# A change to a kernel

A Trainium2 kernel in raw Bass. Each change is traced through the code before it is run; then its result is given, and at the end why.

## The inputs

From the reference program:

~~~python
D_MODEL = 1024
BATCH = 1
SEQ = 512
DEPTH = 4
N_MIXERS = 3
N_NSA = (DEPTH + 2) // 3
N_SGU = (DEPTH + 1) // 3
N_POOL = DEPTH // 3
RMS_EPS = 1e-6
LN_EPS = 1e-5
NEG_INF = -1e30
FORCE_SCORE = 1e9
NSA_HEADS = 16
NSA_KV_GROUPS = 4
NSA_HPG = NSA_HEADS // NSA_KV_GROUPS
NSA_HEAD_DIM = D_MODEL // NSA_HEADS
CMP_BLOCK = 32
CMP_STRIDE = 16
CMP_HIDDEN = 4 * NSA_HEAD_DIM
SEL_BLOCK = 64
SEL_TOPN = 16
WINDOW = 512
NSA_QBLOCK = 64
NSA_IN = NSA_HEADS * NSA_HEAD_DIM + 6 * NSA_KV_GROUPS * NSA_HEAD_DIM + 3 * NSA_HEADS
ROPE_THETA = 500000.0
ROPE_DIM = NSA_HEAD_DIM // 4
SGU_GROUPS = 8
SGU_WIDTH = D_MODEL
SGU_GROUP_DIM = SGU_WIDTH // SGU_GROUPS
SGU_CHUNK = 128
POOL_WINDOWS = (2, 4, 8, 16)
POOL_GROUPS = len(POOL_WINDOWS)
POOL_WIDTH = D_MODEL
POOL_GROUP_DIM = POOL_WIDTH // POOL_GROUPS
FFN_HIDDEN = -(-8 * D_MODEL // (3 * 256)) * 256
kernel_name = 'hybrid_nsa_gmlp_pool_swiglu_trunk'
~~~

The reference program's inputs, by name, type and shape:

~~~text
x: float32 [1, 512, 1024]
positions: int32 [1, 512]
mix_norm: float32 [4, 1024]
ffn_norm: float32 [4, 1024]
final_norm: float32 [1024]
nsa_w_in: float32 [2, 1024, 2608]
nsa_cmp_pos_k: float32 [2, 32, 64]
nsa_cmp_k_w1: float32 [2, 2048, 256]
nsa_cmp_k_w2: float32 [2, 256, 64]
nsa_cmp_pos_v: float32 [2, 32, 64]
nsa_cmp_v_w1: float32 [2, 2048, 256]
nsa_cmp_v_w2: float32 [2, 256, 64]
nsa_w_out: float32 [2, 1024, 1024]
sgu_w_in: float32 [1, 1024, 2048]
sgu_ln_g: float32 [1, 1024]
sgu_ln_b: float32 [1, 1024]
sgu_w_s: float32 [1, 8, 128, 128]
sgu_b_s: float32 [1, 8, 128]
sgu_w_out: float32 [1, 1024, 1024]
pool_w_in: float32 [1, 1024, 1024]
pool_w_grp: float32 [1, 4, 256, 256]
pool_scale: float32 [1, 1024]
pool_w_out: float32 [1, 1024, 1024]
ffn_w_gate_up: float32 [4, 1024, 5632]
ffn_w_down: float32 [4, 2816, 1024]
~~~

## The kernel

This version passes the check below. Parts that the changes do not touch are left out, as marked.

~~~python
from contextlib import ExitStack
import numpy as np
import concourse.bass as bass
from concourse import mybir
F32 = mybir.dt.float32
F32R = mybir.dt.float32r
BF16 = mybir.dt.bfloat16
I32 = mybir.dt.int32
ALU = mybir.AluOpType
ACT = mybir.ActivationFunctionType
AX = mybir.AxisListType
P = 128
S = 512
D = 1024
MT = D // P
TT = S // P
HEADS, GROUPS, DH = 16, 4, 64
NCMP = 32
# ... lines 19 to 21 left out
RING = 4
RAW = 2
AHEAD = RING - 1
KCW = S + 16
POOL_PAD = 16
RMS_EPS, LN_EPS, NEG = 1e-6, 1e-5, -1e30
# ... lines 28 to 31 left out
(VC, KC, KS, KWIN, MIXED, GATE, W2, V, NSA_OUT) = (0, 2, 4, 6, 8, 24, 25, 26, 30)
# ... lines 33 to 37 left out
KEY_DMAS = 32
# ... lines 39 to 55 left out
PAR_COLS = _at
GATES = 3 * HEADS
CON = {"ident": 0, "causal": P, "tril": P + S, "cmask": 2 * P + S, "halves": 2 * P + S + TT * P,
       "end": 2 * P + S + TT * P + GATES}
CON_COLS = CON["end"]
class Plan:
    def __init__(self, mixers):
        self.mixers = mixers
        self.mix, self.ffn, self.nsa = [], [], []
        b = a = 0
        for kind, _ in mixers:
# ... lines 67 to 81 left out
        return sum(1 for c in self.plain if c < self.ffn[l])
    def plain_use(self, b):
        return sum(1 for c in self.plain if c <= b and c % RING == b % RING)
    def out_block(self, l):
        kind = self.mixers[l][0]
        return self.mix[l] + {"nsa": NSA_OUT, "sgu": SGU_OUT, "pool": POOL_OUT}[kind]
# ... lines 88 to 90 left out
    def norm_blocks(self, n):
        return self.out_block(n // 2) if n % 2 else self.part_block(n // 2 - 1, 2)[1]
ITEMS = GROUPS * TT
# ... lines 94 to 100 stand in the diff
        n = HEADS_PER_PACK[t_of(i)]
        out += [(i, 0, 1)] + [(i, r, n) for r in range(1, 9, n)]
# ... lines 103 to 123 stand in the diff
        return [(br, r // 2 + j) for j in range(2) for br in range(2)]
    return [((r + k - 1) // 4, (r + k - 1) % 4) for k in range(n)]
# ... lines 126 to 135 stand in the diff
    plan = Plan(mixers)
    ctx = ExitStack()
    with ctx:
        home = {}
        def sb(name, shape, dt):
            t = ctx.enter_context(nc.sbuf_tensor(name, shape, dt))
            home[name] = nc.sbuf_base - 4 * int(np.prod(shape[1:]))
            return t
        def over(name, shape, base, at, dt=F32):
            return nc.alloc_sbuf_tensor_at(name, shape, dt, offset=home[base] + 4 * at)
        def sem(name):
            return ctx.enter_context(nc.semaphore(name))
        x = sb("x", [P, MT, S], F32)
        xs_hi = sb("xs_hi", [P, MT, S], F32R)
        xs_lo = sb("xs_lo", [P, MT, S], F32R)
# ... lines 151 to 155 left out
        mix_hi = sb("mix_hi", [P, MT, S], F32R)
        mix_lo = sb("mix_lo", [P, MT, S], F32R)
# ... lines 158 to 160 left out
        vstat = sb("vstat", [P, S], F32)
        work = sb("work", [P, 2, S], F32)
        work2 = sb("work2", [P, 2, S], F32)
        rope = sb("rope", [P, 2, S], F32)
        vbd_all = sb("vbd_all", [P, GROUPS, 4, VW], F32)
        vcf = sb("vcf", [P, DH], F32)
# ... lines 167 to 172 stand in the diff
        causal_b = sb("causal_b", [P, S], BF16)
# ... lines 174 to 180 stand in the diff
        ncols = sb("ncols", [P, 2, 2 * TT], F32)
        lstd = sb("lstd", [P, 4, TT], F32)
        attn = over("attn", [P, MT, S], "xs_lo", 0)
        branch = over("branch", [P, 4, 4 * DH], "xs_hi", 4 * S)
# ... lines 185 to 188 left out
        xg = over("xg", [P, MT, S], "xs_hi", 0)
        bank = [ctx.enter_context(nc.psum_tensor(f"bank{i}", [P, S], F32)) for i in range(4)]
        pair = ctx.enter_context(nc.psum_tensor("bank45", [P, 2, S], F32))
# ... lines 192 to 201 stand in the diff
        key_lo = hid_lo[:, :, :].rearrange("p (r g) t -> p r g t", r=2)
        stage_hi, stage_lo = mix_hi[:, 0:4, :], mix_hi[:, 4:8, :]
        kc2 = big[:, :].rearrange("p (v g t) -> p v g t", v=2, g=GROUPS)
        qf = big[:, 0:MT * S].rearrange("p (m t) -> p m t", m=MT)
# ... lines 206 to 212 left out
        con = big[:, 0:CON_COLS]
# ... lines 214 to 218 left out
        def f32(ap):
            return ap.bitcast(F32)
# ... lines 221 to 235 left out
        block_done = sem("block_done")
# ... lines 237 to 250 left out
        kc_rows, stage_hi_ready, stage_lo_ready, key_full = (sem(n) for n in (
            "kc_rows", "stage_hi_ready", "stage_lo_ready", "key_full"))
        kc_pad = sem("kc_pad")
        cm_full, ch_full, ch_turned, ch_ready = (sem(n) for n in (
            "cm_full", "ch_full", "ch_turned", "ch_ready"))
        kcmp_hi, vcmp_full = sem("kcmp_hi"), sem("vcmp_full")
        vbd_zero, vbd_ready, val_ones, val_done = (sem(n) for n in (
            "vbd_zero", "vbd_ready", "val_ones", "val_done"))
        gate_turned, gate_ready, gate_masked = sem("gate_turned"), sem("gate_ready"), sem("gate_masked")
# ... lines 260 to 266 stand in the diff
        v_gelu, ln_step, ln_var, ln_std, vn_ready, row_sums = (sem(n) for n in (
            "v_gelu", "ln_step", "ln_var", "ln_std", "vn_ready", "row_sums"))
        ws_masked, bias_ready, u_gelu, mixed, sv_ready, mix_full, mix_hi_ready, mix_lo_ready = (
            sem(n) for n in ("ws_masked", "bias_ready", "u_gelu", "mixed", "sv_ready", "mix_full",
                             "mix_hi_ready", "mix_lo_ready"))
        pool_step, d_full, d_hi, d_lo, grp_done, y_hi, y_lo, z_pad = (sem(n) for n in (
            "pool_step", "d_full", "d_hi", "d_lo", "grp_done", "y_hi", "y_lo", "z_pad"))
        last_square, most_squares, xg_ready, x_turned, y_act, y_dve = (sem(n) for n in (
            "last_square", "most_squares", "xg_ready", "x_turned", "y_act", "y_dve"))
# ... lines 276 to 285 stand in the diff
        def rows_to(n):
            return sum(1 for k in rows if k <= n)
        def cols_to(n):
            return sum(1 for k in range(n + 1) if k not in rows)
        rows = [n for n in range(plan.norms - 1) if n % 2 or mixers[n // 2][0] == "sgu"]
# ... lines 291 to 294 left out
        def wait_past(eng, sem_, value):
            if not (type(value) is int and value <= 0):
                eng.wait_ge(sem_, value)
# ... lines 298 to 310 left out
        block = ctx.enter_context(nc.Block())
        @block.sync
        def _(sp):
# ... lines 314 to 350 left out
        def _(gp):
# ... lines 352 to 364 left out
            def nsa(l, a):
                for c in range(8):
                    v, k0 = c // 4, 4 * (c % 4)
                    gp.wait_ge(kc_rows, 16 * a + 8 * (v + 1))
                    rows = bass.AP(tensor=big, offset=v * GROUPS * KCW + 2 * k0,
                                   ap=[[2 * GROUPS * KCW, P], [2, 4], [KCW, GROUPS], [16, NCMP]])
                    at = PAR["pos"] + 32 * plan.mixers[l][1] + 16 * v + k0
                    bias = bass.AP(tensor=par, offset=at, ap=[[PAR_COLS, P], [1, 4], [0, GROUPS], [0, NCMP]])
                    nc.gpsimd.tensor_tensor(cm[:, v, bass.ts(c % 4, S)].rearrange("p (k g n) -> p k g n", k=4, g=GROUPS),
                                            rows, bias, ALU.add).then_inc(cm_full, 1)
# ... lines 375 to 384 stand in the diff
                        nc.gpsimd.tensor_copy(vbd_all[NCMP * j:NCMP * (j + 1), g, j, 0:DH],
                                              vcf[NCMP * g:NCMP * (g + 1), :]).then_inc(vbd_ready, 1)
            def columns(n):
                k = cols_of.index(n) + 1
                gp.wait_ge(row_ready, n + 1)
                gp.dma_start(rows_at[k:k + 1, :], rrow[0:1, :]).then_inc(row_saved, 16)
                gp.wait_ge(row_saved, 16 * k)
                gp.dma_start(rcol[:, :, 0], rows_at[k, :].rearrange("(t p) -> p t", p=P),
# ... lines 393 to 406 stand in the diff
                gp.memset(vbd_all[NCMP * j:NCMP * (j + 1), :, j, DH:VW], 1.0).then_inc(vbd_zero, 1)
            gp.wait_ge(vbd_zero, 5)
# ... lines 409 to 419 left out
        def _(act):
# ... lines 421 to 449 left out
            def row(n):
# ... lines 451 to 502 left out
            def nsa(l, a):
                B = plan.mix[l]
                n = norm_of_mixer(l)
                def post(j):
# ... lines 507 to 514 left out
                    for half in range(2):
                        g = 2 * (j % 2) + half
                        src = rt[64 * half:64 * half + 64, :]
# ... lines 518 to 563 left out
                nc.scalar.activation(vcf[:, :], bank[(B + W2) % RING][:, P:P + DH], ACT.Copy).then_inc(vcmp_full, 1)
                act.wait_ge(key_full, 16 * KEY_DMAS * (a + 1))
                for j in range(4):
                    if j == 3:
                        act.wait_ge(gate_turned, a + 1)
                        for t in range(TT):
# ... lines 570 to 579 stand in the diff
                nc.scalar.activation(rope[:, 1, :], work2[:, 0, :], ACT.Sin, scale=col("sign", 0)).then_inc(rope_sin, 1)
                nc.scalar.activation(rope[:, 0, :], tmp[:, 2, :], ACT.Sin).then_inc(rope_sin, 1)
            def queries_high(a, i):
                g, t = i // TT, t_of(i)
                for h in range(2):
# ... lines 585 to 611 stand in the diff
                    nc.scalar.activation(mix_hi[:, 2 * g:2 * g + 2, bass.ts(t, P)],
# ... lines 613 to 623 stand in the diff
                        out_high(i)
            def sgu(l):
                B, n = plan.mix[l], norm_of_mixer(l)
                for half in range(2):
# ... lines 628 to 640 left out
                    for t in range(TT):
                        src = bank[4 + t] if half else bank[(B + t) % RING]
# ... lines 643 to 696 left out
            nc.scalar.activation(ident[:, :], con[:, CON["ident"]:CON["ident"] + P], ACT.Copy).then_inc(con_ready, 1)
# ... lines 698 to 703 stand in the diff
                                 ).then_inc(con_ready, 1)
            nc.scalar.activation(cmask_b[:, :, :].rearrange("p a b -> p (a b)"),
                                 con[:, CON["cmask"]:CON["cmask"] + TT * P], ACT.Copy).then_inc(con_ready, 1)
# ... lines 707 to 730 left out
        def _(dve):
# ... lines 732 to 896 left out
            def nsa(l, a):
# ... lines 898 to 969 left out
                nc.vector.tensor_tensor(kc[:, :, 1, :],
                                        bank[(B + W2) % RING][:, 0:P].rearrange("p (g n) -> p g n", g=GROUPS),
# ... lines 972 to 981 stand in the diff
                        dve.wait_ge(val_done, (TT - 1) * a + t + 1)
                    else:
                        dve.wait_ge(block_done, B + V + 4)
                    nc.vector.tensor_scalar(val[:, t, :, 0:DH],
                                            bank[4 + t][:, :].rearrange("p (b c) -> p b c", c=DH),
                                            rcol[:, t, 0:1], None, ALU.mult).then_inc(taken, 1)
                dve.wait_ge(gate_ready, 4 * (a + 1))
# ... lines 989 to 995 stand in the diff
                for h in range(2):
                    dve.wait_ge(q_hi_ready, 2 * (ITEMS * a + i) + h + 1)
                    nc.vector.scalar_tensor_tensor(
                        out=q_by_half[g][64 - 64 * h:128 - 64 * h, h, :, bass.ts(t, P)],
                        in0=qf[64 * h:64 * h + 64, 2 * g:2 * g + 2, bass.ts(t, P)], scalar=DH ** -0.5,
# ... lines 1001 to 1042 stand in the diff
                    dve.wait_ge(den_step, 4 * (i0 + i) + 2)
                    wait_past(dve, cs_added, i0 + i)
                    nc.vector.tensor_tensor(
                        branch[:, 0:2, :].rearrange("p c (j v) -> p c j v", v=DH), o[:, :, :, 0:DH],
                        d.unsqueeze(3).broadcast_to([P, 2, 4, DH]), ALU.mult).then_inc(cs_scaled, 1)
                def normalize_w(i):
# ... lines 1049 to 1055 stand in the diff
                    dve.wait_ge(den_step, 4 * (i0 + i) + 4)
                    wait_past(dve, osum_ready, i0 + i)
                    nc.vector.tensor_tensor(
                        branch[:, 2, :].rearrange("p (j v) -> p j v", v=DH), o[:, :, 0:DH],
                        d.unsqueeze(2).broadcast_to([P, 4, DH]), ALU.mult).then_inc(w_scaled, 1)
                def out_low(i):
                    g, t = i // TT, t_of(i)
                    tiles = (slice(None), slice(2 * g, 2 * g + 2), bass.ts(t, P))
                    dve.wait_ge(o_hi_ready, i0 + i + 1)
# ... lines 1065 to 1083 stand in the diff
                        out_low(i)
            def sgu(l):
                B, n = plan.mix[l], norm_of_mixer(l)
# ... lines 1087 to 1254 left out
        def _(pe):
            def mm(out_, w, v, start, stop):
                return nc.tensor.matmul(out_, w, v, start=start, stop=stop)
# ... lines 1258 to 1375 left out
            def nsa(l, a):
# ... lines 1377 to 1383 left out
                def rows(k):
                    if k == 2:
                        norm_row(n)
# ... lines 1387 to 1392 left out
                for j in range(MIXED):
                    first = B + j == 0
# ... lines 1395 to 1439 left out
                last.then_inc(block_done, 1)
                def turn_gates():
                    pe.wait_ge(taken, B + V)
                    for t in range(TT):
# ... lines 1444 to 1468 stand in the diff
                            mm(dst[:, bass.ts(j, 2 * NCMP)], q_home[g][:, j, bass.ts(t, P)],
                               kc[:, g, :, :].rearrange("p c n -> p (c n)"), j == 0, False)
                        last = mm(dst[:, 0:2 * P].rearrange("p (j c n) -> p j c n", j=4, c=2)[:, :, 0, :], ident_b[:, :],
# ... lines 1472 to 1516 stand in the diff
                    wait_past(pe, o_lo_ready, i0 + i)
# ... lines 1518 to 1554 stand in the diff
                    out_part(2, 0, 2)
                    pe.wait_ge(o_lo_ready, i0 + ITEMS)
# ... lines 1557 to 1563 stand in the diff
                pe.wait_ge(var_ready, n + 1)
# ... lines 1565 to 1596 left out
            def pool(l):
                B = plan.mix[l]
                n0 = norm_of_mixer(l)
# ... lines 1600 to 1607 left out
                for n in range(MT):
                    m, dst = grouped(l, n)
# ... lines 1610 to 1639 left out
            def turn(k):
                h, t = turned[k]
                pe.wait_ge(xg_ready, 4 * (h + 1))
                if turned_in[k] < RING:
                    pe.wait_ge(taken, plan.blocks - (s_end - turned_in[k]) % RING)
                if turned_in[k] == 5:
                    pe.wait_ge(most_squares, 1)
                if turned_in[k] == 6:
                    pe.wait_ge(var_ready, n + 1)
                for m in range(4):
                    last = nc.tensor.transpose(bank[turned_in[k]][:, bass.ts(m, P)], xg[:, 4 * h + m, bass.ts(t, P)],
                                               ident[:, :])
                last.then_inc(x_turned, 1)
# ... lines 1653 to 1670 left out
    for l, (kind, j) in enumerate(mixers):
# ... lines 1672 to 1696 left out
        both = np.stack([gate, lin], axis=1)
# ... lines 1698 to 1733 left out
    con = np.zeros((P, CON_COLS), np.float32)
# ... lines 1735 to 1748 left out
    plan = Plan(mixers)
# ... lines 1750 to 1765 left out
~~~

## The check

Each version is built for the chip and then run in the instruction-level simulator with its race detector on. The run must end, and the outputs must be finite and agree with the reference within bounds. A version can fail by a data race, a semaphore race, a deadlock, NaN or inf, wrong values, a read of memory that it has not written, or a refusal by the build. The simulator fills memory that was never written with NaN and refuses most reads of bytes that still belong to an earlier tile.

## Change 1, to the kernel above

~~~diff
--- before.py
+++ after.py
@@ -94,7 +94,7 @@
 HEADS_PER_PACK = (4, 2, 1, 1)
 VW = DH + 1
 def t_of(i):
-    return TT - 1 - i % TT
+    return i if i < TT else TT - 1 - i % TT
 def packs_of_layer():
     out = []
     for i in range(ITEMS):
@@ -103,21 +103,38 @@
     return out
 PACKS = packs_of_layer()
 NPACKS = len(PACKS)
-FIRST = [next(p for p, k in enumerate(PACKS) if k[0] == i) for i in range(ITEMS)]
-LAST_S = [max(p for p, k in enumerate(PACKS) if k[0] == i and (k[1] <= 4 or not t_of(i))) for i in range(ITEMS)]
-LAST_IN = [max(p for p in range(NPACKS) if p % 2 == k) for k in range(2)]
-LAST_W = [max(p for p, k in enumerate(PACKS) if k[0] == i) for i in range(ITEMS)]
-UPTO = [sum(1 if PACKS[q][1] == 0 else PACKS[q][2] for q in range(p)) for p in range(NPACKS + 1)]
-TURN, MULT = 2, 3
-SCALE, SUM_T, OUT_T = MULT + 1, MULT + 3, MULT + 4
-Q_HI = 5
-STEPS = NPACKS + OUT_T + 1
-EARLY, LATE = 2, 4
-BY_DVE = [False for _ in PACKS]
-DVE_PACKS = sum(BY_DVE)
-ACT_PACKS = NPACKS - DVE_PACKS
-def rank(p):
-    return sum(1 for k in range(p + 1) if BY_DVE[k] == BY_DVE[p])
+def blocks_of_layer():
+    out = []
+    for i in range(ITEMS):
+        out += [(i, -1, 0)] + [(i, br, kb) for br in range(2) for kb in range(t_of(i) + 1)]
+    return out
+def turns_of_layer():
+    out = []
+    for i in range(ITEMS):
+        mine = [("pack", p) for p in range(NPACKS) if PACKS[p][0] == i]
+        out += mine[:2] + ([("rows", i - 1)] if i else []) + mine[2:]
+    return out + [("rows", ITEMS - 1)]
+def diagonal(b):
+    return BLOCKS[b][1] >= 0 and BLOCKS[b][2] == t_of(BLOCKS[b][0])
+BLOCKS = blocks_of_layer()
+NBLOCKS = len(BLOCKS)
+FIRST_B = [BLOCKS.index((i, -1, 0)) for i in range(ITEMS)]
+LAST_S = [BLOCKS.index((i, 0, t_of(i))) for i in range(ITEMS)]
+LAST_W = [BLOCKS.index((i, 1, t_of(i))) for i in range(ITEMS)]
+TURNS = turns_of_layer()
+HEAD = 4
+def step_of(k):
+    if k < HEAD:
+        return k // 2 - 2
+    return max((k - HEAD) // 2, (4 * (k - 13)) // 5)
+TURNS_AT = {s: [k for k in range(len(TURNS)) if step_of(k) == s] for s in range(-2, NBLOCKS + 1)}
+TURN_OF_PACK = [TURNS.index(("pack", p)) for p in range(NPACKS)]
+TURN_OF_ROWS = [TURNS.index(("rows", i)) for i in range(ITEMS)]
+LAG = 3
+SCALE, SUM_T, OUT_T = LAG + 1, LAG + 3, LAG + 4
+Q_HI = 4
+QUERIES_AT = [step_of(TURN_OF_PACK[next(p for p in range(NPACKS) if PACKS[p][0] == i)]) - Q_HI for i in range(ITEMS)]
+STEPS = NBLOCKS + OUT_T + 1
 def units(p):
     i, r, n = PACKS[p]
     if t_of(i) == 0:
@@ -126,10 +143,10 @@
 def pack_width(p):
     i, r, n = PACKS[p]
     return P if r == 0 else n * P * (t_of(i) + 1)
-def score_bank(l0, p):
-    return (l0 + p % 2) % RING
-def turn_bank(l0, p):
-    return (l0 + 2 + p % 2) % RING
+def score_bank(l0, k):
+    return (l0 + k % 2) % RING
+def turn_bank(l0, b):
+    return (l0 + 2 + b % 2) % RING
 def items_at(s, marks, lag):
     return [i for i in range(ITEMS) if marks[i] + lag == s]
 def build(nc, x_in, positions, stream, params, consts, b_s, out, mixers=MIXERS):
@@ -167,6 +184,7 @@
         par = sb("par", [P, PAR_COLS], F32)
         ident = sb("ident", [P, P], F32)
         tril = sb("tril", [P, P], BF16)
+        allowed = sb("allowed", [P, P], BF16)
         ones = sb("ones", [P, P], F32R)
         halves = sb("halves", [P, GATES], F32)
         ident_b = sb("ident_b", [P, P], BF16)
@@ -174,7 +192,8 @@
         cmask_b = sb("cmask_b", [P, TT, P], BF16)
         kc = sb("kc", [P, GROUPS, 2, NCMP], F32R)
         gates = sb("gates", [P, TT, 3, HEADS], F32)
-        nmax = sb("nmax", [P, 4, 4], F32)
+        nmax_c = sb("nmax_c", [P, 4], F32)
+        prob_c = sb("prob_c", [P, 4, P], F32)
         rden = sb("rden", [P, 3, 4], F32)
         bnst = sb("bnst", [P, TT, 2, 6], F32)
         mv = sb("mv", [P, TT, 2], F32)
@@ -192,10 +211,14 @@
         bank += [pair[:, 0, :], pair[:, 1, :]]
         bank += [ctx.enter_context(nc.psum_tensor(f"bank{i}", [P, S], F32)) for i in (6, 7)]
         tmp = tmp_all[:, 0:4 * S].rearrange("p (k t) -> p k t", k=4)
-        q_home = [mix_hi[:, 4:8, :], mix_hi[:, 4:8, :], xs_hi[:, 0:4, :], xs_hi[:, 0:4, :]]
+        q_home = [mix_hi[:, 4:8, :], mix_lo[:, 4:8, :], xs_hi[:, 0:4, :], xs_hi[:, 0:4, :]]
         q_by_half = [q.rearrange("p (jj h) t -> p h jj t", h=2) for q in q_home]
         val = tmp_all[:, :].rearrange("p (t b c) -> p t b c", t=TT, c=VW)
-        prob, pt = attn[:, 0:4, :], attn[:, 4:8, :]
+        pt = attn[:, 4:8, :]
+        qa = over("qa", [P, 2, S], "xs_lo", 0, F32R)
+        qa_by_half = qa[0:DH, :, :].rearrange("p s (jj h t) -> p s h jj t", jj=2, h=2)
+        unused = over("unused", [P, 2, S], "xs_lo", 2 * S, BF16)
+        nmax = over("nmax", [P, 2, 4, DH], "xs_lo", 3 * S)
         osum = branch[:, 3, :]
         vbd = [vbd_all[:, g, :, :].rearrange("p j v -> p (j v)") for g in range(GROUPS)]
         key_hi = hid_hi[:, :, :].rearrange("p (r g) t -> p r g t", r=2)
@@ -260,7 +283,10 @@
         q_hi_ready, q_lo_ready = sem("q_hi_ready"), sem("q_lo_ready")
         score_ready, max_ready, cmax_ready, prob_ready = (sem(n) for n in (
             "score_ready", "max_ready", "cmax_ready", "prob_ready"))
-        prob_t, pt_act, pt_dve, pv_done = sem("prob_t"), sem("pt_act"), sem("pt_dve"), sem("pv_done")
+        key_pad, allowed_ready, nmax_zero, rows_turned, rows_ready, qa_ready = (sem(n) for n in (
+            "key_pad", "allowed_ready", "nmax_zero", "rows_turned", "rows_ready", "qa_ready"))
+        block_ready, pt_ready, pt_masked, pv_done = (sem(n) for n in (
+            "block_ready", "pt_ready", "pt_masked", "pv_done"))
         den_step, cs_scaled, w_scaled, cs_added, osum_ready = (sem(n) for n in (
             "den_step", "cs_scaled", "w_scaled", "cs_added", "osum_ready"))
         osum_t, o_hi_ready, o_lo_ready = sem("osum_t"), sem("o_hi_ready"), sem("o_lo_ready")
@@ -276,10 +302,12 @@
         s_end = (plan.blocks - 1) % RING
         turned = [(h, t) for h in range(2) for t in range(TT)]
         turned_in = [4, 7, (s_end + 1) % RING, (s_end + 2) % RING, (s_end + 3) % RING, s_end, 5, 6]
-        def wait_copied(eng, a, p):
-            if p >= 0:
-                eng.wait_ge(pt_dve if BY_DVE[p] else pt_act,
-                            a * (DVE_PACKS if BY_DVE[p] else ACT_PACKS) + rank(p))
+        def wait_turn(eng, a, k):
+            kind, n = TURNS[k]
+            if kind == "pack":
+                eng.wait_ge(max_ready, NPACKS * a + n + 1)
+            else:
+                eng.wait_ge(rows_ready, ITEMS * a + n + 1)
         rows_at = nc.dram_tensor("rows_at", (len(mixers), S), F32).ap()
         def norm_steps(n):
             return sum(3 if by_row(k) else 5 for k in range(n))
@@ -375,10 +403,20 @@
                 for j in range(KS, MIXED):
                     for stage, key, ready in ((stage_hi, key_hi, stage_hi_ready), (stage_lo, key_lo, stage_lo_ready)):
                         gp.wait_ge(ready, 4 * a + j - KS + 1)
+                        gp.wait_ge(block_done, plan.mix[l] + MIXED + 2 * (2 * (j - KS) + (stage is stage_lo)) - 2)
                         for half in range(2):
                             for h in range(2):
                                 gp.dma_start(key[64 * h:64 * h + 64, (j - KS) // 2, 2 * (j % 2) + half, :],
                                              stage[64 * half:64 * half + 64, j - KS, :]).then_inc(key_full, 16)
+                gp.wait_ge(key_full, 16 * KEY_DMAS * (a + 1))
+                gp.wait_ge(cm_full, 8 * (a + 1))
+                for row in range(2):
+                    for br in range(2):
+                        if row + br:
+                            gp.wait_ge(key_pad, 4 * a + 2 * row + br)
+                        gp.memset(f32(key_lo[DH + 32 * row:DH + 32 * row + 1, br, :, :].rearrange("p g t -> p (g t)")),
+                                  1.0 if row == br else 0.0).then_inc(key_pad, 1)
+                gp.wait_ge(key_pad, 4 * (a + 1))
                 gp.wait_ge(vcmp_full, a + 1)
                 for g in range(GROUPS):
                     for j in range(4):
@@ -393,14 +431,16 @@
                              allow_slow_non_contiguous=True).then_inc(rcol_full, 16)
                 gp.wait_ge(rcol_full, 16 * k)
             def attention(l, a):
-                for i in range(ITEMS):
-                    e = ITEMS * a + i
-                    gp.wait_ge(cs_scaled, e + 1)
-                    wait_past(gp, osum_t, e)
-                    nc.gpsimd.tensor_tensor(osum, branch[:, 0, :], branch[:, 1, :], ALU.add).then_inc(cs_added, 1)
-                    gp.wait_ge(w_scaled, e + 1)
-                    gp.wait_ge(cs_added, e + 1)
-                    nc.gpsimd.tensor_tensor(osum, osum, branch[:, 2, :], ALU.add).then_inc(osum_ready, 1)
+                i0 = ITEMS * a
+                for s in range(STEPS):
+                    for i in items_at(s, LAST_S, SCALE + 1):
+                        gp.wait_ge(cs_scaled, i0 + i + 1)
+                        wait_past(gp, osum_t, i0 + i)
+                        nc.gpsimd.tensor_tensor(osum, branch[:, 0, :], branch[:, 1, :], ALU.add).then_inc(cs_added, 1)
+                    for i in items_at(s, LAST_W, SCALE + 1):
+                        gp.wait_ge(w_scaled, i0 + i + 1)
+                        gp.wait_ge(cs_added, i0 + i + 1)
+                        nc.gpsimd.tensor_tensor(osum, osum, branch[:, 2, :], ALU.add).then_inc(osum_ready, 1)
             gp.memset(vbd_all[:, :, :, :].rearrange("p g j v -> p (g j v)"), 0.0).then_inc(vbd_zero, 1)
             gp.wait_ge(vbd_zero, 1)
             for j in range(4):
@@ -570,10 +610,10 @@
                             nc.scalar.activation(gates[:, t, :, :].rearrange("p a b -> p (a b)"),
                                                  bank[turn_bank(B + NSA_OUT, 0)][:, P * t:P * t + 3 * HEADS], ACT.Sigmoid,
                                                  scale=rcol[:, t, 0:1]).then_inc(gate_ready, 1)
-                        attention(l, a, 0, EARLY)
+                        attention(l, a, -2, -1)
                     split_after(B + V + j, (B + V + j) % RING)
                     queries_high(a, j)
-                attention(l, a, EARLY, STEPS)
+                attention(l, a, -1, STEPS)
                 out_projection(l)
             def sines():
                 act.wait_ge(rope_step, ROPE_STEPS)
@@ -585,27 +625,31 @@
                     nc.scalar.activation(q_by_half[g][64 * h:64 * h + 64, h, :, bass.ts(t, P)],
                                          qf[64 * h:64 * h + 64, 2 * g:2 * g + 2, bass.ts(t, P)],
                                          ACT.Copy, scale=DH ** -0.5).then_inc(q_hi_ready, 1)
+            def queries_again(a, i):
+                g, t = i // TT, t_of(i)
+                if i > 1:
+                    act.wait_ge(block_ready, NBLOCKS * a + LAST_W[i - 2] + 1)
+                for h in range(2):
+                    nc.scalar.activation(qa_by_half[:, i % 2, h, :, :],
+                                         qf[64 * h:64 * h + 64, 2 * g:2 * g + 2, bass.ts(t, P)],
+                                         ACT.Copy, scale=DH ** -0.5).then_inc(qa_ready, 1)
             def attention(l, a, lo, hi):
-                p0, i0, u0, l0 = NPACKS * a, ITEMS * a, UPTO[NPACKS] * a, plan.out_block(l)
-                def copy_pack(p):
-                    if not BY_DVE[p]:
-                        w = pack_width(p)
-                        act.wait_ge(prob_t, p0 + p + 1)
-                        wait_past(act, pv_done, p0 + p - 3)
-                        nc.scalar.activation(pt[:, p % 4, 0:w], bank[turn_bank(l0, p)][:, 0:w], ACT.Copy
-                                             ).then_inc(pt_act, 1)
+                p0, i0, n0, l0 = NPACKS * a, ITEMS * a, NBLOCKS * a, plan.out_block(l)
+                def rows(i):
+                    queries_again(a, i)
+                    act.wait_ge(rows_turned, i0 + i + 1)
+                    nc.scalar.activation(qa[DH:P, i % 2, :], bank[score_bank(l0, TURN_OF_ROWS[i])][0:DH, :], ACT.Copy
+                                         ).then_inc(rows_ready, 1)
+                def block(b):
+                    w = P if BLOCKS[b][1] < 0 else S
+                    act.wait_ge(block_ready, n0 + b + 1)
+                    wait_past(act, pv_done, n0 + b - 3)
+                    nc.scalar.activation(pt[:, b % 4, 0:w], bank[turn_bank(l0, b)][:, 0:w],
+                                         ACT.Copy if BLOCKS[b][1] < 0 else ACT.Exp).then_inc(pt_ready, 1)
                 def exponents(p):
-                    i, r, n = PACKS[p]
-                    if r == 0:
-                        act.wait_ge(max_ready, u0 + UPTO[p] + 1)
-                        nc.scalar.activation(prob[:, p % 4, 0:P], prob[:, p % 4, 0:P], ACT.Exp).then_inc(prob_ready, 1)
-                    else:
-                        w = P * (t_of(i) + 1)
-                        for j in range(n):
-                            sc = prob[:, p % 4, bass.ts(j, w)]
-                            act.wait_ge(max_ready, u0 + UPTO[p] + j + 1)
-                            nc.scalar.activation(sc, sc, ACT.Exp, bias=nmax[:, p % 4, j:j + 1], scale=-1.0
-                                                 ).then_inc(prob_ready, 1)
+                    i = PACKS[p][0]
+                    act.wait_ge(max_ready, p0 + p + 1)
+                    nc.scalar.activation(prob_c[:, i % 4, :], prob_c[:, i % 4, :], ACT.Exp).then_inc(prob_ready, 1)
                 def out_high(i):
                     g, t = i // TT, t_of(i)
                     act.wait_ge(osum_t, i0 + i + 1)
@@ -613,11 +657,17 @@
                                          bank[7][:, 0:2 * P].rearrange("p (m q) -> p m q", m=2), ACT.Copy
                                          ).then_inc(o_hi_ready, 1)
                 for s in range(lo, hi):
-                    if 0 <= s - TURN < NPACKS:
-                        copy_pack(s - TURN)
-                    if s < NPACKS:
-                        exponents(s)
-                    for i in items_at(s, FIRST, -Q_HI):
+                    for k in TURNS_AT.get(s, []):
+                        if TURNS[k][0] == "rows":
+                            rows(TURNS[k][1])
+                    if 0 <= s < NBLOCKS:
+                        block(s)
+                    for k in TURNS_AT.get(s - 1, []):
+                        if TURNS[k][0] == "pack" and PACKS[TURNS[k][1]][1] == 0:
+                            exponents(TURNS[k][1])
+                    for i in items_at(s, QUERIES_AT, 0):
+                        if i >= 3 * TT:
+                            act.wait_ge(block_ready, n0 + LAST_W[i - TT] + 1)
                         if i >= TT:
                             queries_high(a, i)
                     for i in items_at(s, LAST_W, OUT_T):
@@ -698,6 +748,8 @@
             nc.scalar.activation(halves[:, :], con[:, CON["halves"]:CON["halves"] + GATES], ACT.Copy
                                  ).then_inc(con_ready, 1)
             nc.scalar.activation(tril[:, :], con[:, CON["tril"]:CON["tril"] + P], ACT.Copy).then_inc(con_ready, 1)
+            nc.scalar.activation(allowed[:, :], con[:, CON["tril"]:CON["tril"] + P], ACT.Copy, scale=-NEG
+                                 ).then_inc(allowed_ready, 1)
             nc.scalar.activation(ident_b[:, :], con[:, CON["ident"]:CON["ident"] + P], ACT.Copy
                                  ).then_inc(con_ready, 1)
             nc.scalar.activation(causal_b[:, :], con[:, CON["causal"]:CON["causal"] + S], ACT.Copy
@@ -972,10 +1024,10 @@
                                         f32(kc[:, :, 0, :]), ALU.subtract).then_inc(taken, 1)
                 for j in range(4):
                     if j == 3:
-                        attention(l, a, 0, EARLY)
+                        attention(l, a, -2, -1)
                     split_after(B + V + j, (B + V + j) % RING)
                     queries_low(a, j)
-                attention(l, a, EARLY, LATE)
+                attention(l, a, -1, 0)
                 nc.vector.memset(val[:, :, :, DH:VW], 1.0).then_inc(val_ones, 1)
                 for t in range(TT):
                     if t < TT - 1:
@@ -989,7 +1041,7 @@
                 nc.vector.tensor_scalar(gates[:, 0, 0, :], gates[:, 0, 0, :], col("anyvalid", 0), None, ALU.mult
                                         ).then_inc(gate_masked, 1)
                 dve.wait_ge(gate_masked, a + 1)
-                attention(l, a, LATE, STEPS)
+                attention(l, a, 0, STEPS)
                 out_projection(l)
             def queries_low(a, i):
                 g, t = i // TT, t_of(i)
@@ -1001,42 +1053,48 @@
                         in1=f32(q_by_half[g][64 * h:64 * h + 64, h, :, bass.ts(t, P)]), op0=ALU.mult,
                         op1=ALU.subtract).then_inc(q_lo_ready, 1)
             def attention(l, a, lo, hi):
-                p0, i0, u0, l0 = NPACKS * a, ITEMS * a, UPTO[NPACKS] * a, plan.out_block(l)
+                p0, i0, n0, l0 = NPACKS * a, ITEMS * a, NBLOCKS * a, plan.out_block(l)
                 def maximum(p):
                     i, r, n = PACKS[p]
+                    src = bank[score_bank(l0, TURN_OF_PACK[p])]
                     dve.wait_ge(score_ready, p0 + p + 1)
                     if r == 0:
-                        parts = bank[score_bank(l0, p)][:, 0:2 * P].rearrange("p (j c n) -> p j c n", j=4, c=2)
-                        sc = prob[:, p % 4, 0:P].rearrange("p (j n) -> p j n", j=4)
-                        wait_past(dve, prob_t, p0 + p - 3)
+                        parts = src[:, 0:2 * P].rearrange("p (j c n) -> p j c n", j=4, c=2)
+                        sc = prob_c[:, i % 4, :].rearrange("p (j n) -> p j n", j=4)
+                        if i == 0:
+                            nc.vector.memset(nmax[:, :, :, :].rearrange("p s j c -> p (s j c)"), 0.0
+                                             ).then_inc(nmax_zero, 1)
+                        if i > 3:
+                            dve.wait_ge(block_ready, n0 + FIRST_B[i - 4] + 1)
                         nc.vector.tensor_reduce(sc, parts.rearrange("p j c n -> p j n c"), AX.X, ALU.add
                                                 ).then_inc(cmax_ready, 1)
                         dve.wait_ge(cmax_ready, 2 * (i0 + i) + 1)
-                        nc.vector.tensor_reduce(nmax[:, p % 4, :], sc, AX.X, ALU.max, negate=True
-                                                ).then_inc(cmax_ready, 1)
+                        nc.vector.tensor_reduce(nmax_c[:, :], sc, AX.X, ALU.max, negate=True).then_inc(cmax_ready, 1)
                         dve.wait_ge(cmax_ready, 2 * (i0 + i) + 2)
                         nc.vector.tensor_tensor(
-                            sc, sc, nmax[:, p % 4, :].unsqueeze(2).broadcast_to([P, 4, NCMP]), ALU.add
+                            sc, sc, nmax_c[:, :].unsqueeze(2).broadcast_to([P, 4, NCMP]), ALU.add
                         ).then_inc(max_ready, 1)
                     else:
                         w = P * (t_of(i) + 1)
-                        wait_past(dve, prob_t, p0 + p - 3)
-                        for j in range(n):
-                            nc.vector.tensor_tensor_reduce(
-                                out=prob[:, p % 4, bass.ts(j, w)], in0=bank[score_bank(l0, p)][:, bass.ts(j, w)],
-                                in1=causal_b[:, S - w:S], scale=-1.0, scalar=-NEG, op0=ALU.add, op1=ALU.min,
-                                accum_out=nmax[:, p % 4, j:j + 1]).then_inc(max_ready, 1)
-                def copy_pack(p):
-                    if BY_DVE[p]:
-                        w = pack_width(p)
-                        dve.wait_ge(prob_t, p0 + p + 1)
-                        wait_past(dve, pv_done, p0 + p - 3)
-                        nc.vector.tensor_copy(pt[:, p % 4, 0:w], bank[turn_bank(l0, p)][:, 0:w]).then_inc(pt_dve, 1)
+                        dve.wait_ge(nmax_zero, a + 1)
+                        dve.wait_ge(max_ready, p0 + p - 1)
+                        wait_past(dve, rows_turned, i0 + i - 1)
+                        for k, (br, j) in enumerate(units(p)):
+                            last = nc.vector.tensor_tensor_reduce(
+                                out=unused[:, p % 2, bass.ts(k, w)], in0=src[:, bass.ts(k, w)], in1=causal_b[:, S - w:S], scale=-1.0,
+                                scalar=-NEG, op0=ALU.add, op1=ALU.min, accum_out=nmax[:, i % 2, j, 32 * br:32 * br + 1])
+                        last.then_inc(max_ready, 1)
+                def cover(b):
+                    share = pt[:, b % 4, :].rearrange("p (j q) -> p j q", j=4)
+                    dve.wait_ge(allowed_ready, 1)
+                    dve.wait_ge(pt_ready, n0 + b + 1)
+                    nc.vector.tensor_tensor(share, share, allowed[:, :].unsqueeze(1).broadcast_to([P, 4, P]), ALU.min
+                                            ).then_inc(pt_masked, 1)
                 def normalize_cs(i):
                     g, t = i // TT, t_of(i)
                     d = rden[:, 0:2, :]
                     o = pair[:, :, 0:4 * VW].rearrange("p c (j v) -> p c j v", v=VW)
-                    dve.wait_ge(pv_done, p0 + LAST_S[i] + 1)
+                    dve.wait_ge(pv_done, n0 + LAST_S[i] + 1)
                     nc.vector.reciprocal(d, o[:, :, :, DH]).then_inc(den_step, 1)
                     dve.wait_ge(den_step, 4 * (i0 + i) + 1)
                     nc.vector.tensor_tensor(d, d, gates[:, t, 0:2, 4 * g:4 * g + 4], ALU.mult).then_inc(den_step, 1)
@@ -1049,7 +1107,7 @@
                     g, t = i // TT, t_of(i)
                     d = rden[:, 2, :]
                     o = bank[6][:, 0:4 * VW].rearrange("p (j v) -> p j v", v=VW)
-                    dve.wait_ge(pv_done, p0 + LAST_W[i] + 1)
+                    dve.wait_ge(pv_done, n0 + LAST_W[i] + 1)
                     nc.vector.reciprocal(d, o[:, :, DH]).then_inc(den_step, 1)
                     dve.wait_ge(den_step, 4 * (i0 + i) + 3)
                     nc.vector.tensor_tensor(d, d, gates[:, t, 2, 4 * g:4 * g + 4], ALU.mult).then_inc(den_step, 1)
@@ -1065,19 +1123,16 @@
                     nc.vector.tensor_tensor(mix_lo[tiles], bank[7][:, 0:2 * P].rearrange("p (m q) -> p m q", m=2),
                                             f32(mix_hi[tiles]), ALU.subtract).then_inc(o_lo_ready, 1)
                 for s in range(lo, hi):
-                    if s < NPACKS:
-                        maximum(s)
-                    if 0 <= s - TURN < NPACKS:
-                        copy_pack(s - TURN)
-                    for i in items_at(s, FIRST, 1 - Q_HI):
+                    for k in TURNS_AT.get(s, []):
+                        if TURNS[k][0] == "pack":
+                            maximum(TURNS[k][1])
+                    if 0 < s <= NBLOCKS and diagonal(s - 1):
+                        cover(s - 1)
+                    for i in items_at(s, QUERIES_AT, 0):
                         if i >= TT:
                             queries_low(a, i)
                     for i in items_at(s, LAST_S, SCALE):
-                        if t_of(i):
-                            normalize_cs(i)
-                    for i in items_at(s, LAST_S, SCALE - 1):
-                        if not t_of(i):
-                            normalize_cs(i)
+                        normalize_cs(i)
                     for i in items_at(s, LAST_W, SCALE):
                         normalize_w(i)
                     for i in items_at(s, LAST_W, OUT_T + 1):
@@ -1444,25 +1499,24 @@
                         last = mm(bank[turn_bank(B + NSA_OUT, 0)][:, P * t:P * t + GATES],
                                   work2[0:2 * GATES, 0, bass.ts(t, P)], halves[0:2 * GATES, :], True, True)
                     last.then_inc(gate_turned, 1)
-                steps, rest = attention(l, a)
+                turns, rest = attention(l, a)
                 def first_packs():
                     turn_gates()
                     pe.wait_ge(key_full, 16 * KEY_DMAS * (a + 1))
-                    steps(0, EARLY)
+                    pe.wait_ge(key_pad, 4 * (a + 1))
+                    turns(-2)
                 def next_packs():
                     pe.wait_ge(gate_ready, TT * (a + 1))
-                    steps(EARLY, LATE)
+                    turns(-1)
                 values(B + V, range(4, 8), {1: first_packs, 2: next_packs}, done=val_done)
                 rest()
                 out_projection(l, done=3)
             def attention(l, a):
-                p0, i0, u0, l0 = NPACKS * a, ITEMS * a, UPTO[NPACKS] * a, plan.out_block(l)
+                p0, i0, n0, l0 = NPACKS * a, ITEMS * a, NBLOCKS * a, plan.out_block(l)
                 def scores(p):
                     i, first, n = PACKS[p]
                     g, t = i // TT, t_of(i)
-                    dst = bank[score_bank(l0, p)]
-                    if p0 + p > 1:
-                        pe.wait_ge(max_ready, u0 + UPTO[p - 1] if p else u0 - PACKS[-1][2])
+                    dst = bank[score_bank(l0, TURN_OF_PACK[p])]
                     if first == 0:
                         pe.wait_ge(q_lo_ready, 2 * (i0 + i + 1))
                         for j in range(4):
@@ -1472,45 +1526,65 @@
                                   cmask_b[:, t, :].rearrange("p (j n) -> p j n", j=4), False, True)
                     elif t == 0:
                         for j in range(2):
-                            q = q_home[g][:, units(p)[2 * j][1], 0:P]
                             both = dst[:, bass.ts(j, 2 * P)].rearrange("p (b w) -> p b w", b=2)
-                            mm(both, q, key_hi[:, :, g, 0:P], True, False)
-                            last = mm(both, q, key_lo[:, :, g, 0:P], False, True)
+                            last = mm(both, q_home[g][:, units(p)[2 * j][1], 0:P], key_hi[:, :, g, 0:P], True, True)
                     else:
                         w = P * (t + 1)
                         for k, (br, j) in enumerate(units(p)):
-                            q = q_home[g][:, j, bass.ts(t, P)]
-                            mm(dst[:, bass.ts(k, w)], q, key_hi[:, br, g, 0:w], True, False)
-                            last = mm(dst[:, bass.ts(k, w)], q, key_lo[:, br, g, 0:w], False, True)
+                            last = mm(dst[:, bass.ts(k, w)], q_home[g][:, j, bass.ts(t, P)], key_hi[:, br, g, 0:w],
+                                      True, True)
                     last.then_inc(score_ready, 1)
-                def turn(p):
-                    wait_copied(pe, a, p - 2)
-                    chunks = pack_width(p) // P
-                    each = chunks if PACKS[p][1] == 0 else chunks // PACKS[p][2]
-                    for k in range(chunks):
-                        if k % each == 0:
-                            pe.wait_ge(prob_ready, u0 + UPTO[p] + k // each + 1)
-                        last = nc.tensor.transpose(bank[turn_bank(l0, p)][:, bass.ts(k, P)], prob[:, p % 4, bass.ts(k, P)],
-                                                   ident[:, :])
-                    last.then_inc(prob_t, 1)
-                def products(p):
-                    i, first, n = PACKS[p]
+                def turn_rows(i):
+                    pe.wait_ge(max_ready, p0 + max(p for p in range(NPACKS) if PACKS[p][0] == i) + 1)
+                    for j in range(4):
+                        last = nc.tensor.transpose(bank[score_bank(l0, TURN_OF_ROWS[i])][0:DH, bass.ts(j, P)],
+                                                   nmax[:, i % 2, j, :], ident[:, :])
+                    last.then_inc(rows_turned, 1)
+                def turns(s):
+                    for k in TURNS_AT.get(s, []):
+                        if k > 1:
+                            wait_turn(pe, a, k - 2)
+                        kind, n = TURNS[k]
+                        if kind == "pack":
+                            scores(n)
+                        else:
+                            turn_rows(n)
+                def block(b):
+                    i, br, kb = BLOCKS[b]
                     g, t = i // TT, t_of(i)
-                    wait_copied(pe, a, p)
-                    if first == 0:
+                    dst = bank[turn_bank(l0, b)]
+                    wait_past(pe, pt_ready, n0 + b - 1)
+                    if br < 0:
+                        pe.wait_ge(prob_ready, i0 + i + 1)
+                        last = nc.tensor.transpose(dst[:, 0:P], prob_c[:, i % 4, :], ident[:, :])
+                    else:
+                        if br == 0 and kb == 0:
+                            pe.wait_ge(qa_ready, 2 * (i0 + i + 1))
+                            pe.wait_ge(rows_ready, i0 + i + 1)
+                        mm(dst[:, :].rearrange("p (j q) -> p j q", j=4), key_hi[:, br, g, bass.ts(kb, P)],
+                           q_home[g][:, :, bass.ts(t, P)], True, False)
+                        last = mm(dst[:, :], key_lo[:, br, g, bass.ts(kb, P)], qa[:, i % 2, :], False, True)
+                    last.then_inc(block_ready, 1)
+                def products(b):
+                    i, br, kb = BLOCKS[b]
+                    g, t = i // TT, t_of(i)
+                    if diagonal(b):
+                        pe.wait_ge(pt_masked, 2 * (i0 + i) + br + 1)
+                    else:
+                        pe.wait_ge(pt_ready, n0 + b + 1)
+                    if br < 0:
                         if i == 0:
                             pe.wait_ge(taken, plan.mix[l] + NSA_OUT)
                             pe.wait_ge(val_ones, a + 1)
                             pe.wait_ge(vbd_ready, 16 * (a + 1))
                         wait_past(pe, cs_scaled, i0 + i)
-                        last = mm(bank[4][:, 0:4 * VW], pt[:, p % 4, 0:P], vbd[g], True, True)
+                        last = mm(bank[4][:, 0:4 * VW], pt[:, b % 4, 0:P], vbd[g], True, True)
                     else:
-                        if first == (5 if t else 1):
+                        if br == 1 and kb == 0:
                             wait_past(pe, w_scaled, i0 + i)
-                        for k, (br, j) in enumerate(units(p)):
-                            for kb in range(t + 1):
-                                last = mm(bank[5 + br][:, bass.ts(j, VW)], pt[:, p % 4, bass.ts(k * (t + 1) + kb, P)],
-                                          val[:, kb, g + GROUPS * br, :], kb == 0, kb == t)
+                        for j in range(4):
+                            last = mm(bank[5 + br][:, bass.ts(j, VW)], pt[:, b % 4, bass.ts(j, P)],
+                                      val[:, kb, g + GROUPS * br, :], kb == 0 and j == 0, kb == t and j == 3)
                     last.then_inc(pv_done, 1)
                 def turn_out(i):
                     pe.wait_ge(osum_ready, i0 + i + 1)
@@ -1518,37 +1592,31 @@
                     for m in range(2):
                         last = nc.tensor.transpose(bank[7][:, bass.ts(m, P)], osum[:, bass.ts(m, P)], ident[:, :])
                     last.then_inc(osum_t, 1)
-                def steps(lo, hi):
-                    for s in range(lo, hi):
-                        if s < NPACKS:
-                            scores(s)
-                        if 0 <= s - TURN < NPACKS:
-                            turn(s - TURN)
                 def out_part(k, lo, hi):
                     b = l0 + k
                     if lo == 0:
                         pe.wait_ge(w_lo_ready, b + 1)
                         if k < 2:
-                            pe.wait_ge(max_ready, u0 + UPTO[LAST_IN[k] + 1])
+                            wait_turn(pe, a, max(n for n in range(len(TURNS)) if n % 2 == k))
                         else:
-                            wait_copied(pe, a, LAST_IN[k % 2])
+                            pe.wait_ge(pt_ready, n0 + NBLOCKS - (NBLOCKS - 1 - k) % 2)
                         pe.wait_ge(o_lo_ready, i0 + ITEMS - TT)
                     for m in range(lo, hi):
                         last = mm3(bank[b % RING][:, :], wslot(b % RING, m * P), mix(m), m == 0, m == MT - 1)
                     if hi == MT:
                         last.then_inc(block_done, 1)
                 def rest():
-                    for s in range(LATE, NPACKS + SUM_T):
-                        steps(s, s + 1)
-                        if s == LATE:
-                            products(LATE - 1 - MULT)
-                        if 0 <= s - MULT < NPACKS:
-                            products(s - MULT)
+                    for s in range(NBLOCKS + SUM_T):
+                        turns(s)
+                        if s < NBLOCKS:
+                            block(s)
+                        if 0 <= s - LAG < NBLOCKS:
+                            products(s - LAG)
                         for i in items_at(s, LAST_W, SUM_T):
                             if i < ITEMS - 1:
                                 turn_out(i)
-                        if NPACKS <= s + 1 < NPACKS + MULT:
-                            k = s + 1 - NPACKS
+                        if NBLOCKS <= s + 1 < NBLOCKS + LAG:
+                            k = s + 1 - NBLOCKS
                             out_part(0, 2 * k, 2 * k + 2)
                     out_part(1, 0, MT - 2)
                     turn_out(ITEMS - 1)
@@ -1557,7 +1625,7 @@
                     out_part(0, MT - 2, MT)
                     out_part(1, MT - 2, MT)
                     out_part(2, 2, MT)
-                return steps, rest
+                return turns, rest
             def sgu(l):
                 B, n = plan.mix[l], norm_of_mixer(l)
                 values(B, [(B + t) % RING for t in range(TT)], {1: lambda: norm(n)}, MT * n)
~~~

### Trace

1. Hunks in diff order.
- `t_of`: items 0..3 get t = 0,1,2,3; later items keep 3,2,1,0.
- Tables: `BLOCKS`, `TURNS`, `step_of`, `TURNS_AT`, `FIRST_B`, `LAST_S`, `LAST_W`, `QUERIES_AT`. `score_bank` is now indexed by turn and `turn_bank` by block.
- SBUF: `allowed`, `nmax_c`, `prob_c`. Overlays on `xs_lo`: `qa`, `unused`, `nmax`. Group 1 queries move to `mix_lo[:, 4:8]`.
- Semaphores: `key_pad`, `allowed_ready`, `nmax_zero`, `rows_turned`, `rows_ready`, `qa_ready`, `block_ready`, `pt_ready`, `pt_masked`. `wait_turn` replaces `wait_copied`.
- GpSimd: a `block_done` throttle on the key DMAs, memsets of `key_lo` partitions 64 and 96, and attention sums placed by step.
- ScalarE: `queries_again`, `rows`, `block`, `exponents`, and the `allowed` constant.
- VectorE: `maximum` into `nmax`, `cover`, `normalize_*`.
- TensorE: `scores` with high keys only, `turn_rows`, `block`, `products`, `out_part`, `rest`.

2. Table sizes. Packs per item are 1 + 8/n with n = 4,2,1,1 for t = 0..3, so 3, 5, 9, 9: 26 per group and `NPACKS` = 104. Blocks per item are 1 + 2(t+1) = 3, 5, 7, 9: 24 per group and `NBLOCKS` = 96. `TURNS` holds 104 + 16 = 120 entries, k = 0..119.

3. Overlay space. `qa` takes elements 0..2S of `xs_lo`, `unused` takes 2S..3S (two S rows at 2 bytes), `nmax` takes 3S..4S (2·4·64 = 512 = S), and `pt` starts at 4S. Nothing overlaps. The old `prob` covered 0..4S and was also written inside the `values` span after `score_ready`. The new `nmax` memset follows `dve.wait_ge(score_ready, p0 + p + 1)`, and the first `qa` write follows `exponents(0)`, whose `max_ready` wait depends on that score. This closes.

4. Does the arithmetic of the new scores hold? The first matmul contracts `key_hi` (both halves alike) with high and low query halves. The second has `qa[0:64]` as high queries against low keys, and `qa[64:128]` as the transposed `nmax`. Column 32·br lands on partition 64+32·br, where `key_lo` holds 1.0 if `row == br`, else 0.0. The other `nmax` columns are zero from the memset. The result is score minus the row maximum; its rounding cancels against the ones column of `val`. The values are right if `tril` is oriented key ≤ query; its definition is left out.

5. Is `BF16` for `unused` legal as the output of `tensor_tensor_reduce`? It is in SBUF and `accum_out` is F32. The Trainium skill does not state a builder rule on it, so nothing is found there. The memset starts at partitions 64 and 96 address one partition each in SBUF.

6. Accumulation in `products`: `kb == 0 and j == 0` starts the bank once. Other columns find clear bits and overwrite; the skill's PSUM page describes exactly this idiom, with disjoint columns of one bank. Bank 5+br is written only by its branch. It closes.

7. Start of the schedule. Turns 0,1 are at step -2, turns 2,3 at -1. `rows` 0 is k=5, step 0; block 1 needs it at step 1. Pack k=3 (item 1, r=0) is at step -1, its exponent at step 0, needed by block 3. `prob_c` slot reuse waits on `FIRST_B[i-4]`. For item 4: turn 29, step 12, waits on block 0. No trouble.

8. Can `rows(i)` on ScalarE wait for something behind it? `rows` begins with `queries_again`, which for `i > 1` has `act.wait_ge(block_ready, NBLOCKS * a + LAST_W[i - 2] + 1)`. In ScalarE's step loop `rows(...)` comes before `block(s)`. On TensorE, `block(b)` has `wait_past(pe, pt_ready, n0 + b - 1)`, so it needs ScalarE's exponent of block b-2. ScalarE standing at the head of step s has finished blocks up to s-1, so TensorE can reach at most block s+1. The condition is therefore `LAST_W[i-2] <= s + 1`.

9. Middle trips. `LAST_W` for items 0..7 is 2, 7, 14, 23, 32, 39, 44, 47. The rows turns for i = 2..7 are k = 21, 31, 41, 51, 57, 61, at steps 8, 14, 22, 30, 35, 38.
- i=5: step 30, needs block 23. Holds.
- i=6: step 35, needs block 32. Holds.
- i=7: step 38, needs block 39. 39 ≤ 39 holds, just. TensorE's block 39 asks for `pt_ready` 38, and ScalarE has finished blocks 0..37.
- i=11: k=91, step 4·78//5 = 62, needs `LAST_W[9]` = 63. Holds, just.

10. Last trip. For i=15 no next group puts two packs ahead of it: `return out + [("rows", ITEMS - 1)]` puts it at k=119, not 121. Count: item 15 has turns 115, 116, rows 14 at 117, pack at 118, rows 15 at 119. `step_of(119)` = max(57, 4·106//5) = max(57, 84) = 84. Item 13 has t = 2; the last group starts at block 72, item 12 takes 72..80, item 13 takes 81..87. So `LAST_W[13]` = 87, and 87 > 85.

11. Follow it by value with a = 0. ScalarE enters step 84 with `pt_ready` = 84 (blocks 0..83) and waits for `block_ready >= 88`. TensorE block 84 needs `pt_ready` 83 and runs; block 85 needs 84 and runs; `block_ready` becomes 86. Block 86 needs `pt_ready` 85, which only ScalarE's `block(84)` can give. That instruction stands behind the waiting `queries_again(15)` on ScalarE's own stream. No other engine increments `pt_ready` or `block_ready`. Each waits on the other for ever.

12. Could anything rescue it? Even steps 85 or 86 would not do; at least 86 is needed for block 87, and step 84 is fixed by the table. Engine timing plays no part, as every wait in the cycle is on program order.

13. Remaining places. `out_part` for banks of turns uses turns 118 and 119; for blocks, k=2 asks for 96 - 95%2... (95-2)%2 = 1, so `pt_ready` 95, block 94, even, the same bank. `nmax` reuse waits on `rows_turned` of i-2. `pt` slot reuse waits `pv_done` b-3, meaning block b-4. The GpSimd `block_done` target ends at B+20, below GATE at 24. No earlier certain fault is seen.

14. Weighing. The cycle in steps 10 and 11 is certain on every schedule in the first NSA layer. The operand questions of step 5 are only possible faults. The forecast is a deadlock between ScalarE's `queries_again(15)` and TensorE's `block(86)`.

Verdict before the run: it deadlocks (chance of passing: 4 in 100).

### Result

The version deadlocked.

~~~text
DeadlockException: Deadlock detected!
simulate(): machine quiescent with 29 timeline(s) still parked — deadlock:
  core 0 I-11727: parked on SemWait { wait: SyncWait { sync_type: semaphore, id: 184, ant_name: Some("pt_ready"), wait_mode: sem_ge_imm, wait_value: Some(85), wait_reg: None }, receive_overhead_ns: 29 }
  core 0 I-1454: parked on SemWait { wait: SyncWait { sync_type: semaphore, id: 183, ant_name: Some("block_ready"), wait_mode: sem_ge_imm, wait_value: Some(88), wait_reg: None }, receive_overhead_ns: 8 }
[cut]
~~~

## Trying a fix

Steps 10 and 11 found it: I-11727, waiting for `pt_ready` 85, is TensorE's block 86; I-1454, waiting for `block_ready` 88, is ScalarE's `queries_again(15)`. The list is cut. `step_of` must keep each rows turn at or after `LAST_W[i - 2] - 1`, preserving slot protection.

~~~diff
--- before.py
+++ after.py
@@ -127,5 +127,7 @@
     if k < HEAD:
         return k // 2 - 2
-    return max((k - HEAD) // 2, (4 * (k - 13)) // 5)
+    kind, i = TURNS[k]
+    free = LAST_W[i - 2] - 1 if kind == "rows" and i > 1 else 0
+    return max((k - HEAD) // 2, (4 * (k - 13)) // 5, free)
 TURNS_AT = {s: [k for k in range(len(TURNS)) if step_of(k) == s] for s in range(-2, NBLOCKS + 1)}
 TURN_OF_PACK = [TURNS.index(("pack", p)) for p in range(NPACKS)]
~~~

Only turn 119 moves, from step 84 to 86; every other rows turn already meets the bound. Block 87 then needs `pt_ready` 86, already given by blocks 0 to 85. Turn order is kept, and rows 15 still precede block 94, their first reader. No count or buffer changes. The left-out orientation of `tril`, and races that the deadlock hid, remain the main risks, but a pass is likelier than not. Chance of passing: 76 in 100.

The patched version passed the check.

The run confirms that moving turn 119 to step 86 removes the deadlock and that no hidden fault shows in the simulator; the patched version was not run on a chip. It cures the fault without a new wait. It gives up two steps of lead for the rows of item 15, whose first reader is block 94. Items 7, 11 and 15 now meet the bound with no step to spare. The run also accepts the use of `tril` that the forecast left open.

## Why change 1 failed

The deciding rule comes from the code: a stream passes its waits in order, and at step s ScalarE has raised `pt_ready` only s times in the layer before the slot wait, so TensorE can issue at most block s + 1.

Before the change there was no `qa` and no such wait. ScalarE's `copy_pack` waited for a `pv_done` count of `p0 + p - 3`, which is the product of the pack four back, a fixed distance that no item's length could stretch.

A chip would hang too, since the cycle needs no particular timing. The skill's TensorE and PSUM pages give ScalarE a strict FIFO and keep matmuls in program order. Not run there.

The trace in hindsight. The forecast of the trace was right, and steps 8, 10 and 11 decided it. Step 12 is false in "Even steps 85 or 86 would not do": the condition 87 <= s + 1 is met at step 86, which is where the patched version puts the turn, and only 84 and 85 fail.

Step 4 rested on the left-out definition of `tril`, and step 5 left the BF16 output open. The patched version keeps both, so the check accepts them; the chip is not settled by that.

To carry over. When a slot-reuse wait is placed ahead of an engine's own step work, compare the awaited block with how far the other engine can run ahead, for every item and above all the last, where the schedule table loses its usual spacing.
